# A change to a kernel

A Trainium2 kernel in raw Bass for eight cores. Each change is traced through the code before it is run; then its result is given, and at the end why.

## The inputs

From the reference program:

~~~python
D_MODEL = 1024
BATCH = 1
SEQ = 1024
DEPTH = 1
CHUNK = 64
Q_BLOCK = 128
MEM_LEN = 256
POOL_WIDTH = D_MODEL
POOL_WINDOWS = (2, 4, 8, 16)
POOL_GROUPS = len(POOL_WINDOWS)
POOL_GROUP_DIM = POOL_WIDTH // POOL_GROUPS
DIFF_HEADS = 8
DIFF_HEAD_DIM = 64
DIFF_WIDTH = DIFF_HEADS * 2 * DIFF_HEAD_DIM
LAMBDA_INIT_BASE = 0.8
LAMBDA_INIT_AMP = 0.6
LAMBDA_INIT_RATE = 0.3
REL_BUCKETS = 32
REL_MAX_DIST = 128
CROSS_HEADS = 4
CROSS_HEAD_DIM = D_MODEL // CROSS_HEADS
D_FF = 4 * D_MODEL
IN_WIDTH = POOL_WIDTH + 3 * DIFF_WIDTH
EPS = 1e-6
NEG_INF = -1e30
kernel_name = "hybrid_pool_diffattn_gated_encoder"
_drawn_inputs = setup_inputs
def setup_inputs(seed: int = 0) -> dict:
    key = jax.random.key(seed)
    ks = jax.random.split(key, 32)
    f32 = jnp.float32
    def nrm(k, shape, fan_in):
        return jax.random.normal(k, shape, f32) * (fan_in ** -0.5)
    def gain(k, shape):
        return 1.0 + 0.05 * jax.random.normal(k, shape, f32)
    L = DEPTH
    return {
        "x": jax.random.normal(ks[0], (BATCH, SEQ, D_MODEL), f32),
        "mem": jax.random.normal(ks[1], (BATCH, MEM_LEN, D_MODEL), f32),
        "norm_mix_g": gain(ks[2], (L, D_MODEL)),
        "w_in": nrm(ks[3], (L, D_MODEL, IN_WIDTH), D_MODEL),
        "w_pool_group": nrm(ks[4], (L, POOL_GROUPS, POOL_GROUP_DIM, POOL_GROUP_DIM), POOL_GROUP_DIM),
        "pool_scale": gain(ks[5], (L, POOL_WIDTH)),
        "w_a_proj": nrm(ks[6], (L, POOL_WIDTH, D_MODEL), POOL_WIDTH),
        "lambda_q1": 0.1 * jax.random.normal(ks[7], (L, DIFF_HEAD_DIM), f32),
        "lambda_k1": 0.1 * jax.random.normal(ks[8], (L, DIFF_HEAD_DIM), f32),
        "lambda_q2": 0.1 * jax.random.normal(ks[9], (L, DIFF_HEAD_DIM), f32),
        "lambda_k2": 0.1 * jax.random.normal(ks[10], (L, DIFF_HEAD_DIM), f32),
        "subln_g": gain(ks[11], (L, 2 * DIFF_HEAD_DIM)),
        "rel_bias": 0.1 * jax.random.normal(ks[12], (REL_BUCKETS, DIFF_HEADS), f32),
        "w_b_proj": nrm(ks[13], (L, DIFF_WIDTH, D_MODEL), DIFF_WIDTH),
        "w_gate": nrm(ks[14], (L, D_MODEL, 2 * D_MODEL), D_MODEL),
        "b_gate": 0.01 * jax.random.normal(ks[15], (L, 2 * D_MODEL), f32),
        "w_out": nrm(ks[16], (L, D_MODEL, D_MODEL), D_MODEL),
        "norm_cross_g": gain(ks[17], (L, D_MODEL)),
        "norm_mem_g": gain(ks[18], (L, D_MODEL)),
        "w_cq": nrm(ks[19], (L, D_MODEL, D_MODEL), D_MODEL),
        "w_ckv": nrm(ks[20], (L, D_MODEL, 2 * D_MODEL), D_MODEL),
        "w_co": nrm(ks[21], (L, D_MODEL, D_MODEL), D_MODEL),
        "norm_mlp_g": gain(ks[22], (L, D_MODEL)),
        "w_ff1": nrm(ks[23], (L, D_MODEL, D_FF), D_MODEL),
        "w_ff2": nrm(ks[24], (L, D_FF, D_MODEL), D_FF),
        "final_norm_g": gain(ks[25], (D_MODEL,)),
    }
def setup_inputs(seed=0):
    import zlib
    import numpy as np
    out = dict(_drawn_inputs(seed))
    spreads = {}
    factors = {'lambda_k1': 200.0,
     'lambda_q2': 8.0,
     'lambda_k2': 8.0,
     'subln_g': 2.698,
     'b_gate': 8.0,
     'norm_cross_g': 8.0,
     'norm_mem_g': 8.0,
     'lambda_q1': 64.0,
     'norm_mlp_g': 6.488}
    for name, (base, spread) in spreads.items():
        noise = np.random.default_rng([zlib.crc32(name.encode()), seed]).standard_normal(out[name].shape)
        drawn = base * np.exp(spread * noise) if base else spread * noise
        out[name] = __import__('jax').numpy.asarray(drawn.astype(out[name].dtype))
    for name, factor in factors.items():
        out[name] = (out[name] * factor).astype(out[name].dtype)
    return out
~~~

## The kernel

This version passes the check below. Parts that the changes do not touch are left out, as marked.

~~~python
from contextlib import ExitStack
import numpy as np
import concourse.bass as bass
import concourse.mybir as mybir
F32 = mybir.dt.float32
F32R = mybir.dt.float32r
ALU = mybir.AluOpType
ACT = mybir.ActivationFunctionType
AX = mybir.AxisListType
CORES = 8
P = 128
S = 1024
D = 1024
KT = D // P
ST = S // P
HALF = 512
HEADS = 8
DH = 64
# ... lines 19 to 30 left out
KB = 1024
SPLIT_AHEAD = {"u cols": 4, "mixed": 4, "h cross": 4, "co": 3, "h mlp": 3, "cv": 6, "cross scores": 4, "cross probs": 4,
               "up": 3, "down": 4}
V_MIX, V_CROSS, V_MEM, V_MLP, V_POOL, V_SUB = 0, KT, 2 * KT, 3 * KT, 4 * KT, 5 * KT
# ... lines 35 to 43 left out
DONE = {}
# ... lines 45 to 48 left out
BANK = {}
# ... lines 50 to 63 left out
def _place(what, bank=None, high=False):
    if bank is None:
        bank = _turn[0] % 4
        _turn[0] += 1
    BANK[what] = (bank, _fills[bank], _highs[bank])
    _fills[bank] += 1
    _highs[bank] += high
def _step(*step, units=()):
    PLAN.append(step)
    DONE[step] = len(PLAN)
# ... lines 74 to 76 left out
def _transposes(*what, bank=None, high=True):
    if bank is None:
        bank = 6 + _turn[1] % 2
        _turn[1] += 1
    _place(what, bank, high)
    _step(*what)
def _schedule():
# ... lines 84 to 125 left out
    def ck_steps(c, lo=0, hi=2, banks=(None, None)):
        if lo == 0:
            for d in range(2):
                _place(("ck", c, d), banks[d], high=True)
        for j in range(lo, hi):
            _step("ck", c, j, units=[FIRST[("ck", c)] + j])
    def linear(*job, lo=0, hi=4):
        for j in range(lo, hi):
# ... lines 134 to 140 stand in the diff
        _step("v", pair, j, units=[FIRST[("v", pair)], FIRST[("v", pair)] + 1])
    def gate_steps(part):
        if part % 2 == 0:
            _place(("gate", part // 2), 2)
# ... lines 145 to 149 left out
    def sum_squares(half):
        _place(("x squares", half), 5 - half)
        _step("x squares", half)
    def rstd_rows(half):
        _place(("x rows", half), 5)
# ... lines 155 to 160 left out
    for r in range(3):
        _transposes("own", r, bank=(6, 7, 4)[r])
# ... lines 163 to 170 left out
    for i in range(2):
        _place(("q", i), i)
    linear("q", 0, hi=2)
    for i in range(4):
# ... lines 175 to 181 stand in the diff
        _place(("scores", h, 0), 4)
        _step("scores", h, 0)
        if last:
# ... lines 185 to 187 left out
        _place(("scores", h, 1), 4)
        _step("scores", h, 1)
# ... lines 190 to 194 left out
        for i in range(2):
            _transposes("probs", h, i, high=False)
# ... lines 197 to 200 left out
        _place(("attend", h), 1 if last else 3)
        _step("attend", h)
        if last:
            ck_steps(1, lo=1)
# ... lines 205 to 211 stand in the diff
    _turn[0] = 0
    def u_steps(i):
        _place(("u", i))
# ... lines 215 to 217 left out
    def two(name, after={}, banks=(None, None)):
        for i in range(2):
            _place((name, i), banks[i])
# ... lines 221 to 295 left out
        before, slot, step = min(slots, key=lambda s: s[:2])
# ... lines 297 to 300 left out
HIGH_ACT = FIRST["ck", 1]
HIGH_AHEAD = 2
# ... lines 303 to 319 left out
       for slot, before, step in _slots(RAW_POOLS)]
LOADS = [sum(RAW[v][0] == RAW[u][0] for v in range(u + 1)) for u in range(len(UNITS))]
SPLIT = [(slot, LAST_READ[before] if before >= 0 else step) for slot, before, step in _slots(SPLIT_POOLS)]
def build(nc, t, out):
    ctx = ExitStack()
    with ctx:
        origin = (nc.sbuf_base + 63) // 64 * 64
        def at(name, shape, offset, dt=F32):
            n = 4
            for s in shape[1:]:
                n *= s
            assert origin + offset + n <= nc.sbuf_top, name
            return nc.alloc_sbuf_tensor_at(name, shape, dt, offset=origin + offset)
# ... lines 333 to 345 stand in the diff
        XDIAG = [XT[i][:, KT - 1, :] for i in range(2)]
        XSQ = at("own_squared", [P, D], 112 * KB)
# ... lines 348 to 379 left out
        def keep(name, shape, dt=F32):
            nonlocal o
            offset_of[name] = o
            n = 4
            for s in shape[1:]:
                n *= s
            tensor = at(name, shape, o, dt)
            o += (n + 31) // 32 * 32
            return tensor
        H = keep("residual", [P, D])
        XRSTD = at("x_rstd", [P, S], offset_of["residual"])
# ... lines 391 to 402 left out
        GATE = keep("gates", [P, 2 * D])
        O = keep("attn_out", [P, HEADS, P])
        COLS = keep("columns", [P, P + NVEC + 1])
        IDN = COLS[:, 0:P]
        CC = COLS[:, P:P + NVEC]
        HON = COLS[0:HALO, P + NVEC:]
        GSUB = keep("subln", [P, 1])
        SS = keep("sum_squares", [P, NSTAT])
        VAR = keep("variance", [P, NSTAT])
        SQR = keep("root", [P, NSTAT])
# ... lines 413 to 418 stand in the diff
        SCL = keep("out_factor", [P, HEADS])
        CMX = keep("cross_max", [P, CHEADS])
        CNM = keep("cross_neg_max", [P, CHEADS])
        CLS = keep("cross_sums", [P, CHEADS])
        CRL = keep("cross_recips", [P, CHEADS])
# ... lines 424 to 430 stand in the diff
                WR.append(at(f"w_raw_{len(WR)}", [P, KT * P], start + i * slot_bytes))
        TABLE = at("bias_table", [32, BL + HEADS], shared)
# ... lines 433 to 440 left out
        banks = [ctx.enter_context(nc.psum_tensor(f"bank{b}", [P, HALF], F32)) for b in range(4)]
        SC = ctx.enter_context(nc.psum_tensor("score_banks", [P, 2 * HALF], F32))
        TP = ctx.enter_context(nc.psum_tensor("transpose_banks", [P, 2 * HALF], F32))
        PS = [b[:, :] for b in banks] + [SC[:, 0:HALF], SC[:, HALF:], TP[:, 0:HALF], TP[:, HALF:]]
        def sem(name):
            return ctx.enter_context(nc.semaphore(name))
# ... lines 447 to 458 left out
        x_squared = sem("x_squared")
        x_summed = sem("x_summed")
# ... lines 461 to 467 stand in the diff
        mask_loaded = sem("mask_loaded")
        mask_set = sem("mask_set")
# ... lines 470 to 475 stand in the diff
        mem_t_loaded = sem("mem_t_loaded")
        mem_hi = sem("mem_hi")
# ... lines 478 to 515 left out
        def in_sbuf(*what):
            bank, n, _ = BANK[what]
            return bank_free[bank], n + 1
        def tiles(ap):
            return ap.rearrange("p (k c) -> p k c", c=P)
        def high_taken(*what):
            bank, _, n = BANK[what]
            return bank_hi[bank], n + 1
# ... lines 524 to 528 left out
        def mem_low(engine, waits, i):
            ks = slice(4 * i, 4 * i + 4)
            waits.wait_ge(mem_hi, i + 1)
            engine.tensor_tensor(MNL[:, ks, :], MT[:, ks, :], MNH[:, ks, :].bitcast(F32),
                                 ALU.subtract).then_inc(mem_lo[i], 1)
        def pooled_low(engine, waits, g):
            waits.wait_ge(pooled_hi, g + 1)
            engine.tensor_tensor(PLL[:, g], PL[:, g], PLH[:, g].bitcast(F32), ALU.subtract).then_inc(pooled_lo[g], 1)
        @block.sync
        def _(sp):
            def load_units(lo, hi):
                for u in range(lo, hi):
# ... lines 541 to 544 left out
                    if after:
                        kind, n = after
                        if kind == "unit":
                            sp.wait_ge(w_lo, n + 1)
                        else:
                            sp.wait_ge(tensor_done, n)
# ... lines 551 to 558 left out
            sp.dma_start(TABLE[:], t["bias_table"]).then_inc(table_loaded, 16)
            load_x(0)
            load_units(1, 3)
            sp.dma_start(XS[:], t["x_own"][0:P, :]).then_inc(own_loaded, 16)
            sp.dma_start(XHALO[:], t["x_own"][P:XW, :]).then_inc(own_loaded, 16)
            load_x(1)
            sp.dma_start(ROWS[:], t["rows"].partition_broadcast(P)).then_inc(rows_loaded, 16)
            load_units(3, 4)
            for i in range(3):
                sp.wait_ge(*in_sbuf("bias rows", i))
            sp.dma_start(row_scratch, BR[:]).then_inc(bias_stored, 16)
            sp.wait_ge(tensor_done, DONE["own", 2])
            sp.dma_start(MASK[:], t["front_mask"].partition_broadcast(P)).then_inc(mask_loaded, 16)
            sp.wait_ge(bias_stored, 16)
            def load_bias(h):
                if h:
                    sp.wait_ge(*in_sbuf("scores", h - 1, 1))
                src = row_scratch[h:h + 1, 0:1]
                sp.dma_start(BT[:], bass.AP(src.tensor, src.offset, [[1, P], [1, S]])).then_inc(bias_loaded, 16)
            def store_pooled(n):
                half, g = divmod(n, GROUPS)
                sp.wait_ge(pooled, n + 1)
                c = slice((2 * g + half) * HALF, (2 * g + half + 1) * HALF)
                sp.dma_start(pooled_scratch[:, c], PB[:, n % 2, :]).then_inc(pooled_stored[n % 2], 16)
            load_bias(0)
            load_units(4, 7)
            sp.wait_ge(x_lo, KT + KT // 2)
            sp.wait_ge(x_summed, KT - 1 + KT // 2 - 1)
            for i in range(2):
                sp.dma_start(MN[:, i, :], t["mem"][0, i * P:(i + 1) * P, :]).then_inc(mem_loaded, 16)
# ... lines 589 to 597 left out
            for i in range(4):
                sp.wait_ge(*in_sbuf("mem", i))
            sp.dma_start(mem_scratch, MTS[:].rearrange("p k m -> p (k m)")).then_inc(mem_stored, 16)
            sp.wait_ge(mem_stored, 16)
            sp.dma_start(GATE[:], t["b_gate"][0].partition_broadcast(P)).then_inc(gate_bias_loaded, 16)
            for h in range(1, HEADS):
# ... lines 604 to 606 left out
                if h == HEADS - 1:
                    load_units(loaded, loaded + 2)
                    loaded += 2
                    sp.wait_ge(tensor_done, DONE["k", h, 0, 1])
                    sp.dma_start(MT[:].rearrange("p k m -> p (k m)"), mem_scratch).then_inc(mem_t_loaded, 16)
                    load_units(loaded, loaded + 2)
                    loaded += 2
                    for i in range(2):
# ... lines 615 to 621 stand in the diff
            sp.dma_start(FG[:], t["final_norm_g"].partition_broadcast(P)).then_inc(final_gain_loaded, 16)
            load_units(FIRST["out", 0], len(UNITS))
            for i in range(2):
                sp.wait_ge(out_ready, i + 1)
                c = slice(i * HALF, (i + 1) * HALF)
                sp.dma_start(out[:, c], NAT[1][:, c]).then_inc(out_stored, 16)
            sp.wait_ge(out_stored, 32)
        @block.gpsimd
        def _(pool):
            def high_parts(lo, hi):
                for u in range(lo, hi):
# ... lines 633 to 636 left out
                    nc.gpsimd.tensor_scalar(WH[slot][:], WR[RAW[u][0]][:], 1.0, 1.0, ALU.mult,
                                            ALU.mult).then_inc(w_hi, 1)
            def mask_bias(h):
                pool.wait_ge(bias_loaded, 16 * (h + 1))
                nc.gpsimd.tensor_tensor(BT[:], BT[:], MASK[:], ALU.add).then_inc(bias_ready, 1)
            def windows(lo, hi):
                for n in range(lo, hi):
# ... lines 644 to 652 left out
                    nc.gpsimd.tensor_tensor(dst[:, :, 0:width], src[:, :, 0:width], src[:, :, w:w + width],
                                            ALU.add).then_inc(window, 1)
            def sum_squares(half, lo, hi):
                sums = XRSTD[:, half * HALF:(half + 1) * HALF]
                for k in range(lo, hi):
                    pool.wait_ge(x_squared, KT * half + k + 1)
                    done = (KT - 1) * half + k - 1
                    if k > 1:
                        pool.wait_ge(x_summed, done)
                    nc.gpsimd.tensor_tensor(sums, XTSQ[0][:, 0, :] if k == 1 else sums,
                                            XTSQ[k // 4][:, k % 4, :], ALU.add).then_inc(x_summed, 1)
# ... lines 664 to 669 left out
            pool.wait_ge(x_summed, 2 * (KT - 1))
            nc.gpsimd.memset(MASK[P // 2:P, S - DH:S], NEG * DH ** 0.5).then_inc(mask_set, 1)
# ... lines 672 to 684 left out
        def _(pe):
            mm = nc.tensor.matmul
            def fill(what):
                bank, n, _ = BANK[what]
                if n:
                    pe.wait_ge(bank_free[bank], n)
                return PS[bank]
            def wait_taken(*what):
                pe.wait_ge(*in_sbuf(*what))
# ... lines 694 to 728 left out
            def v_job(pair, j):
                acc = fill(("v", pair, j))
                u = FIRST["v", pair]
                for i in range(2):
                    half, tile = divmod(2 * j + i, 4)
                    c = slice(tile * P, (tile + 1) * P)
                    for k in range(KT):
                        if k % 4 == 0:
                            wh, wl = unit(u + k // 4)
# ... lines 738 to 752 stand in the diff
                columns(("probs", h, i), PM[:, 0, :], i)
            def attend(h):
                acc = fill(("attend", h))
# ... lines 756 to 758 left out
                for i in range(ST):
                    if i % 4 == 0:
                        wait_taken("probs", h, i // 4)
                    ins = mm(acc[:, 0:P], AT[:, i, :], VS[:, 2 * i + h % 2, :], start=(i == 0), stop=(i == ST - 1))
                ins.then_inc(tensor_done, 1)
            def ck_job(c, lo=0, hi=2):
                accs = [fill(("ck", c, d)) if lo == 0 else PS[BANK["ck", c, d][0]] for d in range(2)]
# ... lines 766 to 806 left out
            def sum_squares(half):
                acc = fill(("x squares", half))
                pe.wait_ge(x_summed, (KT - 1) * (half + 1))
# ... lines 810 to 813 left out
            def rstd_rows(half):
                acc = fill(("x rows", half))
                pe.wait_ge(x_diagonals, half + 1)
                mm(acc, ONES[:], XDIAG[half], start=True, stop=True).then_inc(tensor_done, 1)
# ... lines 818 to 971 left out
            for i in range(2):
                wait_taken("cross scores", i)
# ... lines 974 to 1001 left out
        def _(act):
            A = nc.scalar.activation
            high = HIGH_ACT
            def high_for(*step, ahead=None):
                nonlocal high
                needed = NEEDS[DONE[step] - 1]
                if ahead is None:
                    ahead = SPLIT_AHEAD.get(step[0], 2) + HIGH_AHEAD
                while high < min(len(UNITS), needed + ahead):
# ... lines 1011 to 1013 left out
                    act.wait_ge(w_loaded[RAW[high][0]], 16 * LOADS[high])
                    if after:
                        act.wait_ge(tensor_done, after)
                    A(WH[slot][:], WR[RAW[high][0]][:], ACT.Copy).then_inc(w_hi_act, 1)
                    high += 1
                assert high >= min(needed, len(UNITS)), step
            def finished(*step):
                if DONE[step] >= DONE["scores", HEADS - 1, 0]:
                    high_for(*step)
                act.wait_ge(tensor_done, DONE[step])
            def signal_high(ins, *what):
                ins.then_inc(bank_hi[BANK[what][0]], 1)
            def square(what, src, out, column, scale=1.0):
                if SQUARED[what] > 1:
                    act.wait_ge(squared, SQUARED[what] - 1)
                A(out, src, ACT.Square, scale=scale, accum_out=column).then_inc(squared, 1)
            def root(name, c0, n):
                act.wait_ge(var_ready, NORM[name])
                A(SQR[:, c0:c0 + n], VAR[:, c0:c0 + n], ACT.Sqrt).then_inc(root_ready, 1)
            def x_high(half, k):
                act.wait_ge(x_loaded[4 * half + k // 2], 16)
                A(XTH[:, half, k, :], XT[half][:, k, :], ACT.Copy,
                  scale=CC[:, V_MIX + k:V_MIX + k + 1]).then_inc(x_hi, 1)
            def x_square(half, k):
                if half:
                    act.wait_ge(x_summed, max(k, 1))
                A(XTSQ[k // 4][:, k % 4, :], XT[half][:, k, :], ACT.Square).then_inc(x_squared, 1)
            def x_roots(half):
                act.wait_ge(*in_sbuf("x squares", half))
                c = slice(C_X + 4 * half, C_X + 4 * half + 4)
                A(SQR[:, c], VAR[:, c], ACT.Sqrt).then_inc(x_root, 1)
            def rstd_row(half):
                finished("x rows", half)
                A(XRSTD[:, half * HALF:(half + 1) * HALF], PS[BANK["x rows", half][0]],
                  ACT.Copy).then_inc(bank_free[BANK["x rows", half][0]], 1)
# ... lines 1049 to 1059 stand in the diff
                for j in range(lo, hi):
                    finished("v", pair, j)
                    act.wait_ge(x_rstd, 1 + j // 2)
                    for i in range(2):
                        n = 2 * j + i
                        ins = A(VS[:, 2 * n:2 * n + 2, :], tiles(PS[BANK["v", pair, j][0]])[:, 2 * i:2 * i + 2, :],
# ... lines 1066 to 1072 stand in the diff
                finished(*what)
                signal_high(A(dst, PS[BANK[what][0]].rearrange("p (k c) -> p k c", c=P), ACT.Copy, scale=scale), *what)
            def probs_out(h, i):
                finished("probs", h, i)
                signal_free(A(AT[:, 4 * i:4 * i + 4, :], tiles(PS[BANK["probs", h, i][0]]), ACT.Copy), "probs", h, i)
            def head_square(h):
                act.wait_ge(*in_sbuf("attend", h))
                square(("head", h), O[:, h, :], OSQ[:], SS[:, C_SUB + h:C_SUB + h + 1], scale=RL[:, h, 0:1])
            act.dma_start(COLS[:], t["columns"]).then_inc(columns_loaded, 16)
            act.wait_ge(stats_set, 1)
            A(SQR[:, C_OWN:C_OWN + 2], SS[:, C_OWN:C_OWN + 2], ACT.Sqrt).then_inc(root_ready, 1)
# ... lines 1084 to 1101 left out
            for r in range(3):
                ks = slice(3 * r, min(3 * r + 3, KT))
                act.wait_ge(own_t, r + 1)
                signal_high(A(XOH[:, ks, :], XR[:, ks, 0:P], ACT.Copy), "own", r)
            x_roots(0)
# ... lines 1107 to 1114 stand in the diff
            for i in range(2):
                square(("mem", i), MN[:, i, :], MSQ[:], SS[:, C_MEM + i:C_MEM + i + 1])
            v_out(0, 2, 3)
            rstd_row(1)
            root("mem", C_MEM, 2)
            act.wait_ge(rstd_ready, NORM["mem"])
# ... lines 1121 to 1127 stand in the diff
                finished("mem", i)
                bank = BANK["mem", i][0]
                for n in range(2):
                    k = 2 * i + n
                    ins = A(MTS[:, k, :], PS[bank][:, n * MEM:(n + 1) * MEM], ACT.Copy,
                            scale=CC[:, V_MEM + k:V_MEM + k + 1])
                ins.then_inc(bank_free[bank], 1)
# ... lines 1135 to 1146 stand in the diff
            A(LAM[:, 2:4], LAM[:, 0:2], ACT.Exp).then_inc(lam_exp, 1)
# ... lines 1148 to 1159 stand in the diff
                if h in (1, 3, 5):
                    v_out((h + 1) // 2)
            act.wait_ge(mem_t_loaded, 16)
            for i in range(2):
                A(MNH[:, 4 * i:4 * i + 4, :], MT[:, 4 * i:4 * i + 4, :], ACT.Copy).then_inc(mem_hi, 1)
            def pooled_high(g):
                A(PLH[:, g], PL[:, g], ACT.Copy).then_inc(pooled_hi, 1)
            h = HEADS - 1
            for m in range(2):
                high_for("scores", h, m)
                exp(h, m)
            def ck_high(c):
                finished("ck", c, 1)
                for d in range(2):
                    signal_high(A(CKH[:, 2 * c + d, :], PS[BANK["ck", c, d][0]][:, 0:MEM], ACT.Copy), "ck", c, d)
# ... lines 1175 to 1188 left out
            for h in range(HEADS):
                A(O[:, h, :], O[:, h, :], ACT.Copy, scale=SCL[:, h:h + 1]).then_inc(heads_scaled, 1)
# ... lines 1191 to 1193 left out
            for j in range(4):
                act.wait_ge(*in_sbuf("gate", j))
            A(GATE[:], GATE[:], ACT.Sigmoid).then_inc(gate_done, 1)
# ... lines 1197 to 1212 left out
            def h_square(name, source, column, i):
                high_for(*source, i, 15 if source[0] == "down" else 3)
                act.wait_ge(*in_sbuf(*source, i))
# ... lines 1216 to 1244 left out
            for i in range(2):
# ... lines 1246 to 1250 left out
                for cl in range(2):
                    c = 2 * i + cl
                    ins = A(NAT[1][:, c * CDH:(c + 1) * CDH], PS[bank][:, cl * CDH:(cl + 1) * CDH], ACT.Copy,
                            scale=CRL[:, c:c + 1])
# ... lines 1255 to 1264 left out
            for i in range(D_FF // HALF):
                finished("up", i, 3)
                bank = BANK["up", i][0]
                A(FN[:, i % 2, :], PS[bank], ACT.Relu, scale=RS[:, C_H2:C_H2 + 1]).then_inc(bank_free[bank], 1)
                act.wait_ge(*in_sbuf("up", i))
                A(FN[:, i % 2, :], FN[:, i % 2, :], ACT.Square).then_inc(ff_squared, 1)
# ... lines 1271 to 1277 left out
        def _(dve):
# ... lines 1279 to 1286 left out
            def split_for(*step, ahead=None):
                nonlocal split
                needed = NEEDS[DONE[step] - 1]
                if ahead is None:
                    ahead = SPLIT_AHEAD.get(step[0], 2)
                while split < min(len(UNITS), needed + ahead):
                    slot, after = SPLIT[split]
                    if after > DONE[step]:
                        break
                    if split < HIGH_ACT:
                        dve.wait_ge(w_hi, split + 1)
                    else:
                        dve.wait_ge(w_hi_act, split + 1 - HIGH_ACT)
                    V.tensor_tensor(WL[slot][:], WR[RAW[split][0]][:], WH[slot][:].bitcast(F32),
                                    ALU.subtract).then_inc(w_lo, 1)
                    split += 1
                assert split >= needed + min(ahead, 0), step
            def finished(*step):
                split_for(*step)
                dve.wait_ge(tensor_done, DONE[step])
            def bank_of(*what):
                return PS[BANK[what][0]]
            def signal_free(ins, *what):
                ins.then_inc(bank_free[BANK[what][0]], 1)
            def rstd(name, last, c0, n, count, halves=False):
# ... lines 1312 to 1315 left out
                V.tensor_scalar(VAR[:, c], SS[:, c], 1.0 / count, EPS, ALU.mult, ALU.add).then_inc(var_ready, 1)
# ... lines 1317 to 1319 left out
            def columns_low(hi, lo, *what, scale=None):
                split_for(*what)
                dve.wait_ge(*high_taken(*what))
                if scale is None:
                    ins = V.tensor_tensor(lo, tiles(bank_of(*what)), hi.bitcast(F32), ALU.subtract)
                else:
                    ins = V.scalar_tensor_tensor(out=lo, in0=tiles(bank_of(*what)), scalar=scale, in1=hi.bitcast(F32),
# ... lines 1327 to 1330 left out
            def x_low(half, lo, hi):
                for k in range(lo, hi):
                    dve.wait_ge(x_hi, KT * half + k + 1)
                    V.scalar_tensor_tensor(out=XTL[:, half, k, :], in0=XT[half][:, k, :],
                                           scalar=CC[:, V_MIX + k:V_MIX + k + 1],
                                           in1=XTH[:, half, k, :].bitcast(F32), op0=ALU.mult,
                                           op1=ALU.subtract).then_inc(x_lo, 1)
            def x_norm(half):
                c = slice(C_X + 4 * half, C_X + 4 * half + 4)
                dve.wait_ge(tensor_done, DONE["x squares", half])
                signal_free(V.tensor_scalar(VAR[:, c], bank_of("x squares", half)[:, 0:4], 1.0 / D, EPS, ALU.mult,
                                            ALU.add), "x squares", half)
# ... lines 1343 to 1346 left out
                V.tensor_tensor(tiles(XDIAG[half]), RS[:, c].unsqueeze(2).broadcast_to([P, 4, P]),
                                IDN.unsqueeze(1).broadcast_to([P, 4, P]), ALU.mult).then_inc(x_diagonals, 1)
            def k_scale(h, half, ahead=None):
# ... lines 1350 to 1357 stand in the diff
                ks = own_tiles(r)
                n = ks.stop - ks.start
                finished("own", r)
                V.tensor_tensor(XR[:, ks, :], bank_of("own", r)[:, 0:n * XW].rearrange("p (k c) -> p k c", c=XW),
                                CC[:, V_MIX + ks.start:V_MIX + ks.stop].unsqueeze(2).broadcast_to([P, n, XW]),
                                ALU.mult).then_inc(own_t, 1)
            def own_low(r):
                ks = own_tiles(r)
                dve.wait_ge(*high_taken("own", r))
                signal_free(V.tensor_tensor(XOL[:, ks, :], XR[:, ks, 0:P], XOH[:, ks, :].bitcast(F32), ALU.subtract),
                            "own", r)
            def pool_group(n):
                half, g = divmod(n, GROUPS)
                ks = slice(4 * half, 4 * half + 4)
# ... lines 1372 to 1379 left out
                V.scalar_tensor_tensor(out=staged, in0=sums[:, :, 0:P], scalar=mean, in1=XR[:, ks, 0:P],
                                       op0=ALU.mult, op1=ALU.subtract)
                e = slice(P - HALO, P)
                follows(V.tensor_tensor(EDGE[:], sums[:, :, e],
# ... lines 1384 to 1407 stand in the diff
                follows(V.tensor_scalar(CMB[:, h:h + 1], RL[:, h, 1:2], LAM[:, 5:6], LS[:, h, 0:1], ALU.mult, ALU.mult))
                V.scalar_tensor_tensor(out=PM[:, 0, :], in0=PM[:, 1, :], scalar=CMB[:, h:h + 1], in1=PM[:, 0, :],
                                       op0=ALU.mult, op1=ALU.add).then_inc(probs_ready, 1)
            def probs_splits(h):
                for i in range(2):
                    split_for("probs", h, i)
            def head_out(h):
                finished("attend", h)
                signal_free(V.tensor_scalar(O[:, h, :], bank_of("attend", h)[:, 0:P], 1.0, None, ALU.mult), "attend", h)
            def gate_in(j):
# ... lines 1418 to 1420 left out
                signal_free(V.tensor_tensor(g, bank_of("gate", j), g, ALU.add), "gate", j)
# ... lines 1422 to 1425 left out
            for i in range(3):
                dve.wait_ge(tensor_done, DONE["bias rows", i])
# ... lines 1428 to 1430 left out
            V.tensor_scalar(XS[:], XS[:], RS[:, C_OWN:C_OWN + 1], None, ALU.mult).then_inc(own_scaled, 1)
            V.tensor_scalar(XHALO[:], XHALO[:], RS[0:HALO, C_OWN + 1:C_OWN + 2], HON[:, 0:1], ALU.mult,
                            ALU.mult).then_inc(own_scaled, 1)
# ... lines 1434 to 1441 left out
            for i in range(2):
                V.tensor_tensor_reduce(out=LV[:, 2 * i, :], in0=LV[:, 2 * i, :], in1=LV[:, 2 * i + 1, :], scale=1.0,
                                       scalar=0.0, op0=ALU.mult, op1=ALU.add,
                                       accum_out=LAM[:, i:i + 1]).then_inc(lam_dot, 1)
            follows(V.tensor_scalar(GSUB[:], CC[:, V_SUB:V_SUB + 1], 1.0 - LAMBDA_INIT, None, ALU.mult))
            dve.wait_ge(bias_stored, 16)
# ... lines 1448 to 1454 stand in the diff
            rstd("mem", ("mem", 1), C_MEM, 2, D)
            pool_group(2)
# ... lines 1457 to 1481 stand in the diff
            follows(V.tensor_tensor(LAM[:, 4:5], LAM[:, 3:4], LAM[:, 2:3], ALU.subtract))
            V.tensor_scalar(LAM[:, 5:6], LAM[:, 4:5], -LAMBDA_INIT, None, ALU.add).then_inc(lam_ready, 1)
            dve.wait_ge(lam_ready, 1)
            for h in range(HEADS - 1):
                bias_scores(h, 0)
                if h == 0:
                    pool_group(6)
                bias_scores(h, 1)
                if h == 0:
# ... lines 1491 to 1504 stand in the diff
                head_out(h)
                if h % 2:
                    gate_in(h // 2)
# ... lines 1508 to 1514 stand in the diff
                    split_for("gate", h + 1, 1, ahead=0)
# ... lines 1516 to 1522 stand in the diff
                    signal_free(V.tensor_tensor(CKL[:, 2 * c + d, :], bank_of("ck", c, d)[:, 0:MEM],
                                                CKH[:, 2 * c + d, :].bitcast(F32), ALU.subtract), "ck", c, d)
            bias_scores(h, 0)
            split_for("ck", 0, 1, ahead=0)
# ... lines 1527 to 1533 stand in the diff
            head_out(h)
            for g in range(1, GROUPS):
                pooled_low(V, dve, g)
# ... lines 1537 to 1543 stand in the diff
            for i in range(2):
                ks = slice(4 * i, 4 * i + 4)
                columns_low(AH[0][:, ks, :], AL[0][:, ks, :], "u cols", i)
            def scaled_columns(gain, *what):
                i = what[1]
                finished(*what)
                scaled = tiles(T32[:, i, :])
                V.tensor_tensor(scaled, tiles(bank_of(*what)),
                                CC[:, gain + 4 * i:gain + 4 * i + 4].unsqueeze(2).broadcast_to([P, 4, P]),
                                ALU.mult).then_inc(scaled_t, 1)
            def scaled_low(a, *what):
                i = what[1]
                ks = slice(4 * i, 4 * i + 4)
                dve.wait_ge(*high_taken(*what))
                signal_free(V.tensor_tensor(AL[a][:, ks, :], tiles(T32[:, i, :]), AH[a][:, ks, :].bitcast(F32),
                                            ALU.subtract), *what)
            def gated_b(i):
# ... lines 1561 to 1563 left out
                signal_free(V.tensor_tensor(NAT[0][:, c], bank_of("b", i), GATE[:, D + i * HALF:D + (i + 1) * HALF],
                                            ALU.mult), "b", i)
            def gated_a(i):
                c = slice(i * HALF, (i + 1) * HALF)
                finished("a", i, 3)
                signal_free(V.tensor_tensor(GATE[:, c], bank_of("a", i), GATE[:, c], ALU.mult), "a", i)
                dve.wait_ge(*in_sbuf("a", i))
                V.tensor_tensor(NAT[0][:, c], NAT[0][:, c], GATE[:, c], ALU.add).then_inc(merged, 1)
# ... lines 1572 to 1574 left out
            for i in range(2):
                scaled_low(1, "mixed", i)
            gated_b(1)
# ... lines 1578 to 1584 stand in the diff
                finished(job, i, last)
                signal_free(V.tensor_tensor(H[:, c], bank_of(job, i), H[:, c], ALU.add), job, i)
            dve.wait_ge(residual_loaded, 16)
            for i in range(2):
                add_to_h("out", i, 3)
            for i in range(2):
# ... lines 1591 to 1597 stand in the diff
                split_for("cv", i, 3)
                c = slice(i * HALF, (i + 1) * HALF)
                for m in range(2):
                    dve.wait_ge(*high_taken("cv", i, m))
                    signal_free(V.tensor_tensor(CVL[:, m, c], bank_of("cv", i, m), CVH[:, m, c].bitcast(F32),
                                                ALU.subtract), "cv", i, m)
            columns_low(AH[0][:, 4:8, :], AL[0][:, 4:8, :], "cq cols", 1)
            cv_splits(0)
            for i in range(2):
                cs = slice(2 * i, 2 * i + 2)
                finished("cross scores", i)
                follows(V.reduce_max(CMX[:, cs], bank_of("cross scores", i).rearrange("p (c m) -> p c m", c=2), AX.X))
                V.tensor_scalar(CNM[:, cs], CMX[:, cs], -(CDH ** -0.5), None, ALU.mult).then_inc(cross_neg, 1)
            for i in range(2):
                cs = slice(2 * i, 2 * i + 2)
                dve.wait_ge(*in_sbuf("cross scores", i))
# ... lines 1614 to 1646 left out
            for i in range(2):
                c = slice(i * HALF, (i + 1) * HALF)
                V.scalar_tensor_tensor(out=NAT[1][:, c], in0=H[:, c], scalar=RS[:, C_H3:C_H3 + 1], in1=FG[:, c],
                                       op0=ALU.mult, op1=ALU.mult).then_inc(out_ready, 1)
# ... lines 1651 to 1691 left out
~~~

## The check

Each version is built for the chip and then run in the instruction-level simulator with its race detector on. The run must end, and the outputs must be finite and agree with the reference within bounds. A version can fail by a data race, a semaphore race, a deadlock, NaN or inf, wrong values, a read of memory that it has not written, or a refusal by the build. The simulator fills memory that was never written with NaN and refuses most reads of bytes that still belong to an earlier tile.

## Change 1, to the kernel above

~~~diff
--- before.py
+++ after.py
@@ -134,7 +134,7 @@
             _step(*job, j, units=[UNIT[job, j]])
     def k_part(h, half, part):
         if part == 0:
-            _place(("k", h, half), half, high=True)
+            _place(("k", h, half), half)
         _step("k", h, half, part, units=[FIRST[("k", h)]])
     def v_job(pair, j):
         _place(("v", pair, j), 2 + j % 2 if pair == 0 else j % 2)
@@ -175,7 +175,7 @@
         _transposes("mem", i, bank=(6, 7, 2, 6)[i], high=False)
     linear("q", 0, lo=2)
     linear("q", 1, hi=1)
-    _transposes("q heads", 0, bank=6)
+    _transposes("q heads", 0, bank=6, high=False)
     linear("q", 1, lo=1)
     for h in range(HEADS):
         last = h == HEADS - 1
@@ -205,7 +205,7 @@
         else:
             gate_steps(h)
             if h == 1:
-                _transposes("q heads", 1, bank=7)
+                _transposes("q heads", 1, bank=7, high=False)
             if h % 2:
                 for j in range(4):
                     v_job((h + 1) // 2, j)
@@ -333,13 +333,12 @@
         XTH = at("x_t_hi", [P, 2, KT, HALF], 0, F32R)
         XTL = at("x_t_lo", [P, 2, KT, HALF], 32 * KB, F32R)
         VS = at("values", [P, 2 * ST, P], 64 * KB)
-        KS = at("keys_hi_lo", [P, 2, S], 80 * KB, F32R)
+        KS = at("keys", [P, S], 80 * KB)
         PM = at("scores", [P, 2, S], 88 * KB)
         AT = at("probs_t", [P, ST, P], 96 * KB)
         BT = at("bias_tile", [P, S], 104 * KB)
         MASK = at("mask", [P, S], 108 * KB)
-        QD = at("q_hi_twice", [P, HEADS, 2, P], 112 * KB, F32R)
-        QL = at("q_lo_twice", [P, HEADS, 2, P], 120 * KB, F32R)
+        QT = at("q_t", [P, HEADS, P], 112 * KB)
         XT = [at(f"x_t_{i}", [P, KT, HALF], (64, 88)[i] * KB) for i in range(2)]
         XS = at("own_natural", [P, D], 104 * KB)
         XHALO = at("halo_natural", [HALO, D], 108 * KB)
@@ -413,6 +412,7 @@
         RS = keep("rstd", [P, NSTAT])
         LAM = keep("lambda_parts", [P, 8])
         NM = keep("neg_max", [P, 2, 2])
+        NMH = keep("neg_max_halves", [P, 2, 2])
         LS = keep("exp_sums", [P, HEADS, 2])
         RL = keep("exp_recips", [P, HEADS, 2])
         CMB = keep("map1_factor", [P, HEADS])
@@ -424,7 +424,7 @@
         ROWS = keep("rows", [P, 4 * DH + GROUPS * HALO])
         LV = ROWS[:, 0:4 * DH].rearrange("p (i c) -> p i c", c=DH)
         FIX = ROWS[:, 4 * DH:].rearrange("p (g c) -> p g c", c=HALO)
-        OSQ = keep("head_squared", [P, P])
+        OSQ = at("head_squared", [P, P], 117 * KB)
         for start, count in ((offset_of["own_t"], 1), (offset_of["own_t_hi"], 2), (offset_of["attn_out"], 1),
                              (offset_of["gates"], 2), (64 * KB, 4), (32 * KB, 4)):
             for i in range(count):
@@ -461,7 +461,6 @@
         x_root = sem("x_root")
         x_rstd = sem("x_rstd")
         x_diagonals = sem("x_diagonals")
-        k_scaled = sem("k_scaled")
         columns_loaded = sem("columns_loaded")
         table_loaded = sem("table_loaded")
         rows_loaded = sem("rows_loaded")
@@ -470,6 +469,7 @@
         bias_stored = sem("bias_stored")
         bias_loaded = sem("bias_loaded")
         bias_ready = sem("bias_ready")
+        neg_max_ready = sem("neg_max_ready")
         gate_bias_loaded = sem("gate_bias_loaded")
         mem_loaded = sem("mem_loaded")
         mem_stored = sem("mem_stored")
@@ -615,7 +615,8 @@
                         sp.wait_ge(pooled_stored[i], 16 * GROUPS)
                     sp.dma_start(PL[:].rearrange("p g k c -> p (g k c)"), pooled_scratch).then_inc(pooled_loaded, 16)
                 load_units(loaded, split_before_bias(h))
-            sp.wait_ge(k_scaled, 2 * HEADS)
+            for half in range(2):
+                sp.wait_ge(*in_sbuf("k", HEADS - 1, half))
             sp.dma_start(H[:], t["x_own"][0:P, :]).then_inc(residual_loaded, 16)
             load_units(split_before_bias(HEADS - 1), FIRST["out", 0])
             sp.wait_ge(tensor_done, DONE["attend", HEADS - 1])
@@ -738,15 +739,15 @@
                         ins = product(acc[:, i * 2 * P:(i + 1) * 2 * P], XTH[:, half, k, c], XTL[:, half, k, c], wh[:, k % 4, :],
                                       wl[:, k % 4, :], k == 0, k == KT - 1)
                 ins.then_inc(tensor_done, 1)
-            def scores(h, m):
-                fill(("scores", h, m))
-                if m == 0:
-                    for half in range(2):
-                        wait_taken("k", h, half)
+            def scores(h, half):
+                fill(("scores", h, half))
+                wait_taken("k", h, half)
+                if half == 0:
                     wait_taken("q heads", h // 4)
-                for c in range(0, S, HALF):
-                    mm(SC[:, c:c + HALF], QD[:, h, m, :], KS[:, m, c:c + HALF], start=True, stop=False)
-                    ins = mm(SC[:, c:c + HALF], QL[:, h, m, :], KS[:, m, c:c + HALF], start=False, stop=True)
+                r = slice(half * HALF, (half + 1) * HALF)
+                for m in range(2):
+                    d = slice(m * DH, (m + 1) * DH)
+                    ins = mm(PS[4 + m], QT[d, h, :], KS[d, r], start=True, stop=True)
                 ins.then_inc(tensor_done, 1)
             def probs_transposes(h, i):
                 pe.wait_ge(probs_ready, h + 1)
@@ -1049,11 +1050,6 @@
             def take(dst, *job, step, scale=1.0):
                 finished(*step)
                 A(dst, PS[BANK[job][0]], ACT.Copy, scale=scale).then_inc(bank_free[BANK[job][0]], 1)
-            def k_high(h, half):
-                act.wait_ge(k_scaled, 2 * h + half + 1)
-                r = slice(half * HALF, (half + 1) * HALF)
-                A(KS[0:DH, 0, r], PS[half][0:DH, :], ACT.Copy)
-                signal_high(A(KS[DH:P, 1, r], PS[half][DH:P, :], ACT.Copy), "k", h, half)
             def signal_free(ins, *what):
                 ins.then_inc(bank_free[BANK[what][0]], 1)
             def v_out(pair, lo=0, hi=4):
@@ -1066,7 +1062,7 @@
                                 ACT.Copy, scale=RS[:, C_X + n:C_X + n + 1])
                     signal_free(ins, "v", pair, j)
             def exp(h, m):
-                act.wait_ge(*in_sbuf("scores", h, m))
+                act.wait_ge(neg_max_ready, h + 1)
                 A(PM[:, m, :], PM[:, m, :], ACT.Exp, scale=-1.0, bias=NM[:, h % 2, m:m + 1],
                   accum_out=LS[:, h, m:m + 1]).then_inc(exp_done, 1)
             def columns_high(dst, *what, scale=1.0):
@@ -1107,8 +1103,6 @@
             v_out(0, 0, 1)
             v_out(0, 1, 2)
             rstd_row(0)
-            act.wait_ge(x_summed, 2 * (KT - 1))
-            k_high(0, 0)
             x_roots(1)
             act.wait_ge(mem_loaded, 32)
             act.wait_ge(x_summed, 2 * (KT - 1))
@@ -1121,7 +1115,6 @@
             for i in range(2):
                 A(MN[:, i, :], MN[:, i, :], ACT.Copy,
                   scale=RS[:, C_MEM + i:C_MEM + i + 1]).then_inc(mem_scaled, 1)
-            k_high(0, 1)
             v_out(0, 3, 4)
             act.wait_ge(bias_stored, 16)
             for i in range(4):
@@ -1135,12 +1128,7 @@
             take(QN[:, 0:HALF], "q", 0, step=("q", 0, 3))
             def q_high(i):
                 finished("q heads", i)
-                bank = PS[BANK["q heads", i][0]].rearrange("p (h c) -> p h c", c=P)
-                hs = slice(4 * i, 4 * i + 4)
-                A(QD[0:DH, hs, 0, :], bank[0:DH], ACT.Copy)
-                A(QD[DH:P, hs, 0, :], bank[0:DH], ACT.Copy)
-                A(QD[0:DH, hs, 1, :], bank[DH:P], ACT.Copy)
-                signal_high(A(QD[DH:P, hs, 1, :], bank[DH:P], ACT.Copy), "q heads", i)
+                signal_free(A(QT[:, 4 * i:4 * i + 4, :], tiles(PS[BANK["q heads", i][0]]), ACT.Copy), "q heads", i)
             q_high(0)
             take(QN[:, HALF:], "q", 1, step=("q", 1, 3))
             act.wait_ge(lam_dot, 2)
@@ -1148,12 +1136,10 @@
             for h in range(HEADS - 1):
                 for m in range(2):
                     exp(h, m)
-                k_high(h + 1, 0)
                 if h == 0:
                     act.wait_ge(pooled, 2 * GROUPS)
                 for i in range(2):
                     probs_out(h, i)
-                k_high(h + 1, 1)
                 head_square(h)
                 if h == 1:
                     q_high(1)
@@ -1350,8 +1336,10 @@
                 split_for("k", h, half, 1, ahead=ahead)
                 dve.wait_ge(*in_sbuf("x rows", half))
                 dve.wait_ge(tensor_done, DONE["k", h, half, 1])
-                V.tensor_tensor(PS[half], PS[half], XRSTD[:, half * HALF:(half + 1) * HALF],
-                                ALU.mult).then_inc(k_scaled, 1)
+                if h == 0:
+                    dve.wait_ge(x_summed, 2 * (KT - 1))
+                r = slice(half * HALF, (half + 1) * HALF)
+                signal_free(V.tensor_tensor(KS[:, r], PS[half], XRSTD[:, r], ALU.mult), "k", h, half)
             def own_tiles(r):
                 return slice(3 * r, min(3 * r + 3, KT))
             def own_gain(r):
@@ -1384,24 +1372,24 @@
                                         FIX[:, g, :].unsqueeze(1).broadcast_to([P, KT // 2, HALO]), ALU.mult))
                 V.scalar_tensor_tensor(out=staged[:, :, e], in0=EDGE[:], scalar=mean, in1=XR[:, ks, e], op0=ALU.mult,
                                        op1=ALU.subtract).then_inc(pooled, 1)
-            def k_low(h, half, ahead=None):
+            def k_splits(h, half, ahead=None):
                 split_for("k", h, half, 1, ahead=ahead)
-                dve.wait_ge(*high_taken("k", h, half))
-                r = slice(half * HALF, (half + 1) * HALF)
-                V.tensor_tensor(KS[DH:P, 0, r], PS[half][0:DH, :], KS[0:DH, 0, r].bitcast(F32), ALU.subtract)
-                signal_free(V.tensor_tensor(KS[0:DH, 1, r], PS[half][DH:P, :], KS[DH:P, 1, r].bitcast(F32),
-                                            ALU.subtract), "k", h, half)
             def v_splits(pair, lo=0, hi=4):
                 for j in range(lo, hi):
                     split_for("v", pair, j, ahead=None if pair else 0)
-            def bias_scores(h, m):
-                split_for("scores", h, m, ahead=0)
-                dve.wait_ge(tensor_done, DONE["scores", h, m])
+            def bias_scores(h, half):
+                split_for("scores", h, half, ahead=0)
+                dve.wait_ge(tensor_done, DONE["scores", h, half])
                 dve.wait_ge(bias_ready, h + 1)
-                signal_free(V.tensor_tensor_reduce(out=PM[:, m, :], in0=SC[:, :], in1=BT[:], scale=-(DH ** -0.5),
-                                                   scalar=3e38, op0=ALU.add, op1=ALU.min,
-                                                   accum_out=NM[:, h % 2, m:m + 1]), "scores", h, m)
-                split_for("scores", h, m)
+                r = slice(half * HALF, (half + 1) * HALF)
+                for m in range(2):
+                    ins = V.tensor_tensor_reduce(out=PM[:, m, r], in0=PS[4 + m], in1=BT[:, r], scale=-(DH ** -0.5),
+                                                 scalar=3e38, op0=ALU.add, op1=ALU.min, accum_out=NMH[:, half, m:m + 1])
+                signal_free(ins, "scores", h, half)
+                if half:
+                    dve.wait_ge(*in_sbuf("scores", h, 1))
+                    V.tensor_tensor(NM[:, h % 2, :], NMH[:, 0, :], NMH[:, 1, :], ALU.min).then_inc(neg_max_ready, 1)
+                split_for("scores", h, half)
             def combine(h):
                 dve.wait_ge(exp_done, 2 * h + 2)
                 follows(V.reciprocal(RL[:, h, :], LS[:, h, :]))
@@ -1448,7 +1436,7 @@
             v_splits(0, 1, 2)
             k_scale(0, 0, ahead=0)
             x_norm(1)
-            k_low(0, 0, ahead=0)
+            k_splits(0, 0, ahead=0)
             pool_group(0)
             pool_group(1)
             split_for("q", 0, 1, ahead=0)
@@ -1457,25 +1445,16 @@
             k_scale(0, 1, ahead=0)
             pool_group(3)
             v_splits(0, 2, 3)
-            k_low(0, 1, ahead=0)
+            k_splits(0, 1, ahead=0)
             split_for("q", 0, 2, ahead=1)
             pool_group(4)
             pool_group(5)
             split_for("q", 0, 3, ahead=2)
             v_splits(0, 3, 4)
-            def q_low(i):
+            def q_splits(i):
                 split_for("q heads", i, ahead=3 - i)
-                dve.wait_ge(*high_taken("q heads", i))
-                bank = bank_of("q heads", i).rearrange("p (h c) -> p h c", c=P)
-                hs = slice(4 * i, 4 * i + 4)
-                for m in range(2):
-                    r = slice(m * DH, (m + 1) * DH)
-                    for rr in range(2):
-                        ins = V.tensor_tensor(QL[rr * DH:(rr + 1) * DH, hs, m, :], bank[r],
-                                              QD[r, hs, m, :].bitcast(F32), ALU.subtract)
-                signal_free(ins, "q heads", i)
             split_for("q", 0, 3)
-            q_low(0)
+            q_splits(0)
             split_for("q", 1, 3)
             split_for("scores", 0, 0, ahead=0)
             dve.wait_ge(lam_exp, 1)
@@ -1491,14 +1470,14 @@
                     pool_group(7)
                 combine(h)
                 k_scale(h + 1, 0)
-                k_low(h + 1, 0)
+                k_splits(h + 1, 0)
                 probs_splits(h)
                 if h % 2 or h == HEADS - 2:
                     split_for("gate", h, 1, ahead=1)
                 k_scale(h + 1, 1)
                 if h % 2 and h < HEADS - 2:
                     split_for("v", (h + 1) // 2, 0, ahead=-1)
-                k_low(h + 1, 1)
+                k_splits(h + 1, 1)
                 if h == 0:
                     for i in range(2):
                         dve.wait_ge(pooled_stored[i], 16 * GROUPS)
@@ -1508,7 +1487,7 @@
                 if h in (0, 2, 4):
                     split_for("scores", h + 1, 0, ahead=1)
                 if h == 1:
-                    q_low(1)
+                    q_splits(1)
                 if h % 2:
                     v_splits((h + 1) // 2)
                 if h == HEADS - 2:
@@ -1516,7 +1495,7 @@
                     mem_low(V, dve, 0)
             h = HEADS - 1
             mem_low(V, dve, 1)
-            def ck_low(c):
+            def ck_splits(c):
                 split_for("ck", c, 1)
                 for d in range(2):
                     dve.wait_ge(*high_taken("ck", c, d))
@@ -1527,7 +1506,7 @@
             bias_scores(h, 1)
             gate_in(h // 2)
             combine(h)
-            ck_low(0)
+            ck_splits(0)
             probs_splits(h)
             pooled_low(V, dve, 0)
             split_for("ck", 1, 1)
@@ -1537,7 +1516,7 @@
             split_for("u", 1, 1, ahead=0)
             rstd("subln", ("head", h), C_SUB, HEADS, P)
             V.tensor_tensor(SCL[:], RS[:, C_SUB:C_SUB + HEADS], RL[:, :, 0], ALU.mult).then_inc(head_factors, 1)
-            ck_low(1)
+            ck_splits(1)
             for i in range(2):
                 ks = slice(4 * i, 4 * i + 4)
                 columns_low(PTH[:, ks, :], PTL[:, ks, :], "heads", i, scale=GSUB[:, 0:1])
@@ -1578,7 +1557,7 @@
             for i in range(2):
                 gated_a(i)
             columns_low(AH[0][:, 0:4, :], AL[0][:, 0:4, :], "merged", 0)
-            ck_low(2)
+            ck_splits(2)
             columns_low(AH[0][:, 4:8, :], AL[0][:, 4:8, :], "merged", 1)
             def add_to_h(job, i, last):
                 c = slice(i * HALF, (i + 1) * HALF)
@@ -1591,7 +1570,7 @@
                 scaled_columns(V_CROSS, "h cross", i)
             for i in range(2):
                 scaled_low(1, "h cross", i)
-            ck_low(3)
+            ck_splits(3)
             rstd("h1", ("h1", 1), C_H1, 1, D, halves=True)
             columns_low(AH[0][:, 0:4, :], AL[0][:, 0:4, :], "cq cols", 0)
             def cv_splits(i):
~~~

### Trace

1. The hunks in order.
   - `_place(("k", h, half), half)`: banks 0/1 no longer count a high.
   - The two `q heads` transposes, banks 6 and 7: `high=False`.
   - KS becomes F32 [P, S] at 80 KB; QD and QL become QT [P, 8, P] F32 at 112 KB.
   - New NMH [P, 2, 2]; OSQ moves from the kept area to 117 KB.
   - Semaphore `k_scaled` goes; `neg_max_ready` comes.
   - sync's residual load waits on `in_sbuf("k", 7, half)`.
   - PE `scores(h, half)` writes banks 4 and 5, one map each, from QT and KS.
   - ACT: `k_high` and one `x_summed` wait go; `exp` waits on `neg_max_ready`; `q_high` is one copy.
   - DVE: `k_scale` writes KS and frees the bank; `bias_scores` works by halves; `k_low` and `q_low` become `k_splits` and `q_splits`; `ck_low` is renamed.

2. High counts. `_place` does `_highs[bank] += high`, and both `signal_high` and `high_taken` go through BANK. The `k` and `q heads` signals go with their waits, so later counts on banks 0, 1, 6 and 7 drop together. Each job still frees its bank once: `k` in `k_scale`, `q heads` in `q_high`. ACT's `signal_free` is defined in ACT's block before `q_high` runs. All four printed `ck_low` calls are renamed.

3. Shapes. QT takes 8·128·4 = 4096 bytes, 112 to 116 KB. KS takes 4 KB, 80 to 84 KB. OSQ takes 512 bytes from 117 KB, clear of QT. The kept area gains 32 bytes and loses 512. `tiles(PS[bank])` is [P, 4, 128], matching `QT[:, 4*i:4*i+4, :]`.

4. Score matmuls. For m = 0, `QT[0:64, h, :]` and `KS[0:64, r]`; for m = 1, partitions 64 to 127. Both operands are F32, start on the same partition (0 or 64), and N = 512 fills one bank. Can the two row tiles collide? The Trainium skill's PSUM page names different row tiles writing one bank as the hazard; here they write `PS[4 + m]`, banks 4 and 5. `then_inc` sits on the second only; the TensorE page has matmuls end in program order. Each has `start=True, stop=True` alone in its bank. The value is q·k in full fp32, replacing the sum of split parts, so accuracy is not lost.

5. Bank 5 at head 0. `_place(("scores", h, 0), 4)` counts bank 4 only, while m = 1 writes bank 5, where `x rows` 1 was placed. Previously both k halves were awaited, and `k_scale(0, 1)` waits for `x rows` 1 to be taken. Now `scores(0, 0)` waits for k half 0 only. Is ACT's read in `rstd_row(1)` still ordered? `scores` also does `wait_taken("q heads", 0)`, signalled by `q_high(0)`, which is issued on ACT after `rstd_row(1)`. The Trainium skill's TensorE page calls the ACT queue strict FIFO, and `take` and `finished` waits stand between. That q wait closes it.

6. Later trips on banks 4 and 5. `scores(h, 1)` fills after the free of `scores(h, 0)`, which is attached to the m = 1 reduce, behind the m = 0 reduce on DVE. So both banks have been read. For `scores(h+1, 0)` the free of `scores(h, 1)` does the same.

7. KS at first write. `k_scale(0, 0)` waits for `x rows` 0 taken (ACT, after `rstd_row(0)`), for the k matmul, and now for `x_summed` ≥ 14. The old first writer was ACT, after `rstd_row(0)`, `k_scaled` and the same 14. So each old predecessor is kept. Can the wait deadlock? The old ACT stood at 14 in the same place, so the squares feeding it are issued earlier; DVE's next call, `x_norm(1)`, waited on `x squares` 1, which PE runs only after 14. The held multiply fed `k_high` and, behind it, `k_low`; `k_high` was itself behind 14. Nothing new waits on itself.

8. KS reuse. `k_scale(h+1, 0)` follows `combine(h)`, hence `bias_scores(h, 1)`, which waited `DONE["scores", h, 1]`. PE has then read all of KS for head h. The following scores wait for each half's free count. At head 7 sync waits for both halves before overwriting XRSTD through H; the frees come from the multiply that reads XRSTD.

9. Maximum by halves. The reduce takes in0 from PSUM and in1 `BT[:, r]` from SBUF: one PSUM input, legal. It writes `NMH[:, half, m:m+1]`, four distinct cells. The combining min waits `in_sbuf("scores", h, 1)`, signalled by the last reduce, so the VectorE warning that a drain does not protect a same-engine read is met. NM is the min over both halves of −s/8, so `exp` with scale −1 and bias NM is the usual softmax numerator. `neg_max_ready` is h + 1 after head h: 1, 4 for h = 3, 8 at the last.

10. PM, NM and BT reuse. `bias_scores(h+1, 0)` now writes both maps' first halves. PM[:, 1] was read by `combine(h)`, before `probs_ready`; PM[:, 0] by the probs transposes, which precede `scores(h+1, 0)` on PE. Both are covered by `DONE["scores", h+1, 0]`. NMH's reader has finished because `combine(h)` waited `exp_done`, itself behind `neg_max_ready`. BT is reloaded after the last free, with all four reduces behind it.

11. New cycle through `exp`? `exp(h, 0)` now waits for both halves. At h = 0 DVE passes `pool_group(6)` in between, and ACT's wait on `pooled` comes after its exps. At h = 7 DVE passes `split_for("ck", 0, 1, ahead=0)`; `HIGH_ACT = FIRST["ck", 1]`, so ck 0's high parts come from gpsimd. ACT has already run `high_for("scores", 7, 0)`, up to four units ahead, against two for DVE. Whether `ck 1, 0` stands before `scores(7, 1)`, and the slot tables, are left out. The printed lines show no cycle.

12. QT. ACT writes heads 0–3 in `q_high(0)`, 4–7 in `q_high(1)`; PE waits `q heads` h//4 at half 0. The scores of heads 0–3 do not read the later half. The first bytes lie where QD's heads 0–3 were, by the same engine at the same place.

13. OSQ at 117 KB. QD's heads 4–7 held 116 to 120 KB, first written at h = 1, whereas OSQ is now written in `head_square(0)`. Could an older tenant be live? `head_square(0)` waits for attend 0 taken, signalled by `head_out(0)` after DVE's `pooled_stored` waits, and ACT itself waited `pooled` 8. That covers pooling staging and the earlier mem work. QN, live until `q heads` 1, has its address left out. After `scores(7, 1)` the range may be reused, and `head_square(7)` comes after attend 7; the later tenants' addresses are left out too. Successive OSQ writes wait on `squared`. No printed line puts another live tensor there.

14. Removed ACT waits. `x_roots(1)` waits on its own bank, the mem squares keep `x_summed` 14, and `v_out` waits `finished("v", ...)`. Nothing printed relied on `k_scaled` beyond KS and H.

15. Forecast: a pass. The riskiest new access with a printed answer is the write of bank 5 by `scores(0, 0)`, closed by `wait_taken("q heads", h // 4)` behind `rstd_row(1)`. What remains open is the OSQ address against hidden tenants, with no evidence of a clash.

Verdict before the run: it passes the check (chance of passing: 80 in 100).

### Result

The version passed the check. It also gave the right result on a Trainium2 chip.

## Why change 1 passed

A near version read memory that it had not written, or went out of bounds:

~~~text
RuntimeError: Attempt to read data for sbuf tensor x_rstd_98 (id: 55) accessed memory that's potentially conflicting with
  - residual_97 (line 332, 
~~~

From that version to this one:

~~~diff
--- before.py
+++ after.py
@@ -425,5 +425,5 @@
         LV = ROWS[:, 0:4 * DH].rearrange("p (i c) -> p i c", c=DH)
         FIX = ROWS[:, 4 * DH:].rearrange("p (g c) -> p g c", c=HALO)
-        OSQ = H[:, 0:P]
+        OSQ = at("head_squared", [P, P], 117 * KB)
         for start, count in ((offset_of["own_t"], 1), (offset_of["own_t_hi"], 2), (offset_of["attn_out"], 1),
                              (offset_of["gates"], 2), (64 * KB, 4), (32 * KB, 4)):
~~~

The easiest place to break was the new home of OSQ. `square(("head", h), ...)` writes it once per head, from `head_square(0)` on, while the k scaling of later heads still reads `XRSTD[:, r]`.

`XRSTD` is laid over the residual: `at("x_rstd", [P, S], offset_of["residual"])`. In the near version `OSQ = H[:, 0:P]`, so `head_square(0)` would put squares over the first 128 columns of the row factors. `k_scale(1, 0)` still reads in time: on DVE it stands before `head_out(0)`, whose free `head_square(0)` awaits. `k_scale(2, 0)` and the half 0 of later heads read those columns after the squares are written, because `combine(1)` waits for exps that follow `head_square(0)` on ACT. The message names this pair of tensors: a read of `x_rstd` conflicting with `residual`. The reading instruction is not named; in the printed order the first such read is the multiply of `k_scale(2, 0)`.

`at("head_squared", [P, P], 117 * KB)` keeps it right. QT fills 8·128·4 = 4096 bytes, 112 to 116 KB, and OSQ takes 512 bytes from 117 KB, the space freed by dropping QD and QL. H itself is loaded only after `sp.wait_ge(*in_sbuf("k", HEADS - 1, half))` for both halves, whose frees come from the multiplies that read XRSTD. The rule, from the message, is that the simulator refuses most reads through the old name of bytes last written under another tensor's name.

The trace in hindsight. The forecast was right. Step 13 treated the deciding place, the new OSQ address, and step 8 the overlap of XRSTD and H; neither said that OSQ must not lie over XRSTD while later heads read it.

The "up to four units ahead" of step 11 is right as a bound: `SPLIT_AHEAD.get(step[0], 2) + HIGH_AHEAD` gives 2 + 2 = 4 beyond `needed`.

Steps 11 and 13 rested partly on left-out lines: the slot tables and the later tenants near 117 KB. The result settles both doubts for the simulator, and the chip run gave the right result. The bank 5 order in step 5 held in the run.

To carry over. When a scratch tensor moves in a kernel with hand-set offsets, list every name laid over the target bytes and check that the last read through each old name precedes the scratch's first write, on every loop trip.
